# A change to a kernel

A Trainium2 kernel in Tile for eight cores. Each change is traced through the code before it is run; then its result is given, and at the end why.

## The inputs

From the reference program:

~~~python
D_MODEL = 1024
BATCH = 1
SEQ = 512
DEPTH = 2
CHUNK = 64
HEAD_DIM = 64
A_HEADS = 8
A_LEFT_CHUNKS = 8
A_BAND = (A_LEFT_CHUNKS + 1) * CHUNK
REL_CLIP = 128
A_WIDTH = A_HEADS * HEAD_DIM
B_HEADS = 8
B_KV_HEADS = 2
B_WINDOW = 128
B_LEFT_CHUNKS = B_WINDOW // CHUNK - 1
B_BAND = (B_LEFT_CHUNKS + 1) * CHUNK
B_WIDTH = B_HEADS * HEAD_DIM
B_KV_WIDTH = B_KV_HEADS * HEAD_DIM
N_BRANCHES = 2
IN_COLS = 3 * A_WIDTH + B_WIDTH + 2 * B_KV_WIDTH + N_BRANCHES * D_MODEL
D_FF = 2816
N_EXPERTS = 8
TOP_K = 2
D_FF_EXPERT = 1408
N_DENSE = (DEPTH + 1) // 2
N_MOE = DEPTH // 2
EPS = 1e-6
NEG_INF = -1e30
kernel_name = "hybrid_chunk_relpos_swa_sink_moe"
_drawn_inputs = setup_float32
def setup_float32(seed: int = 0) -> dict:
    key = jax.random.key(0)
    ks = jax.random.split(key, 20)
    def nrm(k, shape, scale):
        return jax.random.normal(k, shape, jnp.float32) * scale
    return {
        "x": nrm(ks[0], (BATCH, SEQ, D_MODEL), 1.0),
        "norm_mix": 1.0 + nrm(ks[1], (DEPTH, D_MODEL), 0.05),
        "w_in": nrm(ks[2], (DEPTH, D_MODEL, IN_COLS), D_MODEL ** -0.5),
        "b_gate": nrm(ks[3], (DEPTH, N_BRANCHES * D_MODEL), 0.1),
        "rel_bias": nrm(ks[4], (DEPTH, A_HEADS, 2 * REL_CLIP + 1), 0.1),
        "sinks": nrm(ks[5], (DEPTH, B_HEADS), 0.5),
        "w_branch_a": nrm(ks[6], (DEPTH, A_WIDTH, D_MODEL), A_WIDTH ** -0.5),
        "w_branch_b": nrm(ks[7], (DEPTH, B_WIDTH, D_MODEL), B_WIDTH ** -0.5),
        "w_out": nrm(ks[8], (DEPTH, D_MODEL, D_MODEL), D_MODEL ** -0.5),
        "norm_ffn": 1.0 + nrm(ks[9], (DEPTH, D_MODEL), 0.05),
        "ffn_w_gate": nrm(ks[10], (N_DENSE, D_MODEL, D_FF), D_MODEL ** -0.5),
        "ffn_w_up": nrm(ks[11], (N_DENSE, D_MODEL, D_FF), D_MODEL ** -0.5),
        "ffn_w_down": nrm(ks[12], (N_DENSE, D_FF, D_MODEL), D_FF ** -0.5),
        "w_router": nrm(ks[13], (N_MOE, D_MODEL, N_EXPERTS), D_MODEL ** -0.5),
        "moe_w_gate": nrm(ks[14], (N_MOE, N_EXPERTS, D_MODEL, D_FF_EXPERT), D_MODEL ** -0.5),
        "moe_w_up": nrm(ks[15], (N_MOE, N_EXPERTS, D_MODEL, D_FF_EXPERT), D_MODEL ** -0.5),
        "moe_w_down": nrm(ks[16], (N_MOE, N_EXPERTS, D_FF_EXPERT, D_MODEL), D_FF_EXPERT ** -0.5),
        "norm_final": 1.0 + nrm(ks[17], (D_MODEL,), 0.05),
    }
def setup_float32(seed=0):
    import zlib
    import numpy as np
    out = dict(_drawn_inputs(seed))
    spreads = {}
    factors = {'b_gate': 3.989, 'rel_bias': 2.921, 'sinks': 3.804}
    for name, (base, spread) in spreads.items():
        noise = np.random.default_rng([zlib.crc32(name.encode()), seed]).standard_normal(out[name].shape)
        drawn = base * np.exp(spread * noise) if base else spread * noise
        out[name] = __import__('jax').numpy.asarray(drawn.astype(out[name].dtype))
    for name, factor in factors.items():
        out[name] = (out[name] * factor).astype(out[name].dtype)
    return out
def setup_inputs():
    return {k: jnp.asarray(v).astype(jnp.bfloat16) for k, v in setup_float32(0).items()}
~~~

## The kernel

This version passes the check below.

~~~python
from concourse import mybir, bass
from concourse.masks import make_identity
from concourse.kernels.custom_comms.mesh import tile_mesh_allgather_device, tile_mesh_alltoall_device
BF = mybir.dt.bfloat16
F16 = mybir.dt.float16
F32 = mybir.dt.float32
ACT = mybir.ActivationFunctionType
OP = mybir.AluOpType
AX = mybir.AxisListType
G = [list(range(8))]
W8 = ("core_a", "core_b", "hbm")
C = 160
EPS = 1e-6
NEG = -1e30
def input_shard_spec():
    return {
        "x": (None, W8, None),
        "rel_bias": (None, W8, None),
        "sinks": (None, W8),
        "ffn_w_gate": (None, None, W8),
        "ffn_w_up": (None, None, W8),
        "ffn_w_down": (None, W8, None),
        "moe_w_gate": (None, W8, None, None),
        "moe_w_up": (None, W8, None, None),
        "moe_w_down": (None, W8, None, None),
    }
def kernel(tc, ins, outs):
    nc = tc.nc
    pool, sp = nc.gpsimd, nc.sync
    NOSYNC = mybir.DependencyInfo(mybir.DependencyClass.NoSync, mybir.DependencyReason.DATA)
    SYNC = mybir.DependencyInfo(mybir.DependencyClass.Sync, mybir.DependencyReason.DATA)
    class InOrder:
        def __init__(self, eng):
            self.eng, self.prev = eng, None
        def __getattr__(self, name):
            if name in ("dma_start", "partition_id"):
                return getattr(self.eng, name)
            def call(*a, **k):
                m = getattr(self.eng, name)(*a, **k)
                if not hasattr(m, "ins"):
                    return m
                if self.prev is not None:
                    tc.add_manual_dep(m.ins, self.prev.ins.name, NOSYNC, reason="order")
                self.prev = m
                return m
            return call
    pe, dve, act = InOrder(nc.tensor), InOrder(nc.vector), InOrder(nc.scalar)
    with tc.sbuf_pool(name="wts", bufs=1) as wp, tc.sbuf_pool(name="cst", bufs=1) as cp, \
            tc.sbuf_pool(name="wrk", bufs=1) as sb, tc.psum_pool(name="ps", bufs=8) as pp, \
            tc.tile_pool(name="dr", bufs=1, space=bass.MemoryType.DRAM) as dp:
        def psum(shape=(128, 512), dt=F32):
            return pp.tile(list(shape), dt, name="ps", tag="ps")
        LNEXP = "natural_log_exp_and_others"
        pid = sp.partition_id()
        xs = cp.tile([64, 1024], BF, name="xs")
        act.dma_start(out=xs[:], in_=ins["x"][0])
        act.preload_act_table_set(LNEXP)
        gstg = cp.tile([44, 128], BF, name="gstg")
        act.dma_start(out=gstg[0:16], in_=ins["norm_mix"].rearrange("l (k p) -> (l k) p", p=128))
        act.dma_start(out=gstg[16:32], in_=ins["norm_ffn"].rearrange("l (k p) -> (l k) p", p=128))
        act.dma_start(out=gstg[32:40], in_=ins["norm_final"].rearrange("(k p) -> k p", p=128))
        sp.dma_start(out=gstg[40:44], in_=ins["b_gate"].rearrange("l (b r) -> (l b) r", b=2)[:, bass.ds(pid * 128, 128)])
        wqk, wv, wgt, wab, wo = [], [], [], [], []
        hist = []
        anchor = [None]
        def ld(out, in_):
            d = sp.dma_start(out=out, in_=in_)
            if len(hist) >= 3:
                tc.add_manual_dep(d.ins, hist[-3].ins.name, SYNC, reason="pace")
            if hist:
                tc.add_manual_dep(d.ins, hist[-1].ins.name, NOSYNC, reason="order")
            if anchor[0] is not None:
                tc.add_manual_dep(d.ins, anchor[0].ins.name, SYNC, reason="window")
                anchor[0] = None
            hist.append(d)
        def load_qkv(l):
            wqk.append(wp.tile([128, 8, 256], BF, name=f"wqk{l}", tag="wqk"))
            wv.append(wp.tile([128, 8, 128], BF, name=f"wv{l}", tag="wv"))
            win = ins["w_in"][l].rearrange("(k p) c -> p k c", p=128)
            for t, c0, src in (
                (wqk[l], 0, pid * 64), (wqk[l], 64, pid * 64 + 1536),
                (wqk[l], 128, pid * 64 + 512), (wqk[l], 192, (pid // 4) * 64 + 2048),
                (wv[l], 0, pid * 64 + 1024), (wv[l], 64, (pid // 4) * 64 + 2176),
            ):
                ld(t[:, :, c0:c0 + 64], win[:, :, bass.ds(src, 64)])
        def load_g(l):
            wgt.append(wp.tile([128, 8, 256], BF, name=f"wgt{l}", tag="wgt"))
            win = ins["w_in"][l].rearrange("(k p) c -> p k c", p=128)
            for b in range(2):
                for h in range(2):
                    ld(wgt[l][:, 4 * h:4 * h + 4, b * 128:(b + 1) * 128], win[:, 4 * h:4 * h + 4, bass.ds(pid * 128 + (2304 + b * 1024), 128)])
        def load_ab(l):
            wab.append(wp.tile([128, 8, 1024], BF, name=f"wab{l}", tag="wab"))
            for h in range(4):
                for b, n in ((0, "w_branch_a"), (1, "w_branch_b")):
                    ld(wab[l][64 * b:64 * b + 64, 2 * h:2 * h + 2], ins[n][l].rearrange("(r p) d -> p r d", p=64)[:, 2 * h:2 * h + 2])
        def load_o(l, hs):
            if len(wo) <= l:
                wo.append(wp.tile([128, 8, 1024], BF, name=f"wo{l}", tag="wo"))
            for h in hs:
                ld(wo[l][:, h:h + 1], ins["w_out"][l].rearrange("(k p) d -> p k d", p=128)[:, h:h + 1])
        ffw = wp.tile([128, 11 * 1024], BF, name="ffw", tag="ffmd")
        fg = ffw[:, 0:2816].rearrange("p (k c) -> p k c", k=8)
        fu = ffw[:, 2816:5632].rearrange("p (k c) -> p k c", k=8)
        fd = ffw[:, 5632:8704].rearrange("p (k c) -> p k c", k=3)
        def load_fgu():
            for h in range(2):
                for t, n in ((fg, "ffn_w_gate"), (fu, "ffn_w_up")):
                    ld(t[:, 4 * h:4 * h + 4], ins[n][0].rearrange("(k p) c -> p k c", p=128)[:, 4 * h:4 * h + 4])
        def load_fd():
            ld(fd[:, 0:1], ins["ffn_w_down"][0, 0:128].rearrange("(f p) d -> p f d", p=128))
            ld(fd[:, 1:2], ins["ffn_w_down"][0, 128:256].rearrange("(f p) d -> p f d", p=128))
            ld(fd[0:96, 2], ins["ffn_w_down"][0, 256:352])
        mg = wp.tile([128, 8, 1408], BF, name="mg")
        mu = wp.tile([128, 8, 1408], BF, name="mu")
        def load_gu(ch):
            for n, t in (("moe_w_gate", mg), ("moe_w_up", mu)):
                a, b = ((0, 256), (256, 512), (512, 768), (768, 1024), (1024, 1408))[ch]
                for h in range(2):
                    ld(t[:, 4 * h:4 * h + 4, a:b], ins[n][0, 0].rearrange("(k p) c -> p k c", p=128)[:, 4 * h:4 * h + 4, a:b])
        def load_md():
            md = wp.tile([128, 11, 1024], BF, name="md", tag="ffmd")
            mdv = ins["moe_w_down"][0, 0].rearrange("(k p) c -> p k c", p=128)
            for f in range(0, 11, 2):
                ld(md[:, f:f + 2], mdv[:, f:f + 2]) if f < 10 else ld(md[:, 10:11], mdv[:, 10:11])
            return md
        load_qkv(0)
        idb = cp.tile([128, 128], BF, name="idb")
        make_identity(nc, idb[:])
        rbt = cp.tile([1, 2, 257], BF, name="rbt")
        pool.dma_start(out=rbt[:], in_=ins["rel_bias"].rearrange("l o c -> o l c"))
        snk = cp.tile([128, 2], BF, name="snk")
        pool.dma_start(out=snk[:], in_=ins["sinks"].rearrange("l o -> o l").to_broadcast([128, 2]))
        ones = cp.tile([128, 128], BF, name="ones")
        dve.memset(ones[:], 1.0)
        epst = cp.tile([128, 1], F32, name="epst")
        dve.memset(epst[:], EPS)
        wz = cp.tile([128, 512], BF, name="wz")
        dve.memset(wz[:], 0.0)
        def warm(n, cols=512):
            if n:
                ps = psum()
                for _ in range(n):
                    pe.matmul(ps[:, 0:cols], ones[:], wz[:, 0:cols], start=True, stop=True, skip_group_check=True)
        xT = [sb.tile([128, 4, 64], F32, name=f"xT{c}", bufs=2) for c in range(2)]
        xps = psum((128, 8, 64), BF)
        for k in range(8):
            pe.transpose(xps[:, k], xs[:, k * 128:(k + 1) * 128], idb[0:64, 0:64])
        for c in range(2):
            dve.tensor_copy(xT[c][:], xps[:, 4 * c:4 * c + 4])
        gps = psum((128, 44), BF)
        pe.transpose(gps[:], gstg[:], idb[0:44, 0:44])
        gn = cp.tile([128, 44], F32, name="gn")
        dve.tensor_copy(gn[:], gps[:])
        bh = cp.tile([128, 4], F32, name="bh")
        dve.tensor_scalar(bh[:], gps[:, 40:44], 0.5, None, OP.mult)
        def rel_tables():
            crow = cp.tile([1, 2, 128], BF, name="crow")
            extt = cp.tile([1, 2, 384], BF, name="extt")
            d_ = dve.tensor_copy(extt[:, :, 0:257], rbt[:])
            for l in range(2):
                d_ = dve.tensor_copy(extt[:, l, 257:384], rbt[:, l, 256:257].to_broadcast([1, 127]))
                d_ = dve.tensor_copy(crow[:, l], rbt[:, l, 256:257].to_broadcast([1, 128]))
            dT = cp.tile([128, 2, 256], BF, name="dT")
            with nc.allow_non_contiguous_dma(reason="toeplitz"):
                e = extt[:]
                for l in range(2):
                    src = bass.AP(tensor=e.tensor, offset=e.offset + 1 + 384 * l, ap=[list(e.ap[0]), [1, 128], [1, 256]])
                    act.dma_start(out=dT[:, l], in_=src)
            return dT, crow
        tabs = []
        def rms(xh, gi, tok=False, w=(0, 0, 0)):
            warm(w[0])
            ps = psum((128, 64))
            xg, sqs = [], []
            for c in range(2):
                sq = sb.tile([128, 4, 64], BF, name="sq", bufs=2)
                act.activation(sq[:], xh[c][:], ACT.Square)
                sqs.append(sq)
            for c in range(2):
                t = sb.tile([128, 4, 64], F32, name="xg", bufs=2)
                dve.tensor_tensor(t[:], xh[c][:], gn[:, gi * 8 + 4 * c:gi * 8 + 4 * c + 4].unsqueeze(2).to_broadcast([128, 4, 64]), OP.mult)
                xg.append(t)
            if gi == 0:
                tabs.extend(rel_tables())
            lps = None
            if tok:
                lps = psum((64, 8))
            for c in range(2):
                for k in range(4):
                    pe.matmul(ps[:], ones[:], sqs[c][:, k], start=(c == 0 and k == 0), stop=(c == 1 and k == 3))
                warm(w[1 + c])
            if tok:
                p1 = psum((64, 1))
                for c in range(2):
                    for k in range(4):
                        pe.matmul(p1[:], sqs[c][:, k], ones[:, 0:1], start=(c == 0 and k == 0), stop=(c == 1 and k == 3))
                for k in range(8):
                    pe.matmul(lps[:], xg[k // 4][:, k % 4], wr32[:, k], start=(k == 0), stop=(k == 7))
            ln = sb.tile([128, 64], F32, name="ln")
            act.activation(ln[:], ps[:], ACT.Ln, bias=epst[:], scale=1.0 / 1024)
            rb = sb.tile([128, 64], F32, name="rb")
            act.activation(rb[:], ln[:], ACT.Exp, scale=-0.5)
            hT = [sb.tile([128, 4, 64], F16, name="hT", bufs=2) for c in range(2)]
            for c in range(4):
                dve.tensor_tensor(hT[c // 2][:, 2 * (c % 2):2 * (c % 2) + 2], xg[c // 2][:, 2 * (c % 2):2 * (c % 2) + 2], rb[:].unsqueeze(1).to_broadcast([128, 2, 64]), OP.mult)
            if not tok:
                return hT
            l1 = sb.tile([64, 1], F32, name="l1")
            act.activation(l1[:], p1[:], ACT.Ln, bias=epst[0:64], scale=1.0 / 1024)
            r1 = sb.tile([64, 1], F32, name="r1")
            act.activation(r1[:], l1[:], ACT.Exp, scale=-0.5)
            return hT, lps, r1
        def xchg(pairs, pat=None, a2a=False, sizes=None):
            with tc.collective(replica_groups=G, shared_outs=[p[0] for p in pairs], sems=len(pairs)) as cc:
                for i, p in enumerate(pairs):
                    d, s_ = p[0], p[1]
                    pt, aa, sz = p[2] if len(p) > 2 else (pat, a2a, sizes)
                    kw = {"rearrange" if aa else "repeat": pt}
                    inc = cc.remote_dma_broadcast_einops(d, s_, remote_sem=cc.sems[i], sizes=sz, **kw)
                    cc.wait_inc(cc.sems[i], inc, acquire=[d])
        def gather_h(hT):
            hAt = sb.tile([128, 4, 8, 2, 64], F16, name="hA")
            hA = [hAt[:, c] for c in range(4)]
            xchg([(hA[c].rearrange("p r k t -> p r (k t)"), hT[c // 2][:, 2 * (c % 2):2 * (c % 2) + 2].rearrange("p k t -> p (k t)")) for c in range(4)], "R p f -> S p R f")
            return hA
        def r8(ap):
            return ap.rearrange("p (r t) -> p r t", r=8)
        def table(name):
            act.preload_act_table_set(name)
        hT = rms(xT, 0, w=(1, 0, 6))
        table("exp_and_others")
        hA0 = gather_h(hT)
        wr = cp.tile([128, 8, 8], BF, name="wr")
        d_ = act.dma_start(out=wr[:], in_=ins["w_router"][0].rearrange("(k p) e -> p k e", p=128))
        tc.add_manual_dep(d_.ins, dve.prev.ins.name, SYNC, reason="late")
        idh = cp.tile([128, 128], F16, name="idh")
        d_ = dve.tensor_copy(idh[:], idb[:])
        onesr = cp.tile([1, 256], BF, name="onesr")
        dve.memset(onesr[:], 1.0)
        dT, crow = tabs
        iof = cp.tile([128, 128], F32, name="iof")
        pool.iota(iof[:], [[1, 128]], base=-127, channel_multiplier=1, allow_small_or_imprecise_dtypes=True)
        jdb = cp.tile([128, 128], BF, name="jdb")
        dve.tensor_scalar(jdb[:], iof[:], 0.0, None, OP.is_equal)
        it = cp.tile([128, 192], F32, name="it")
        pool.iota(it[:], [[-1, 192]], base=64, channel_multiplier=1, allow_small_or_imprecise_dtypes=True)
        it2 = cp.tile([128, 192], F32, name="it2")
        dve.tensor_scalar(it2[:], it[:], -1.0, None, OP.mult)
        dve.tensor_tensor(it2[:], it2[:], it[:], OP.max)
        sl8 = cp.tile([128, 8], F32, name="sl8")
        for h in range(8):
            dve.memset(sl8[:, h:h + 1], -(2.0 ** -(h + 1)))
        slope = cp.tile([128, 1], F32, name="slope")
        pidv = dve.partition_id()
        dve.tensor_copy(slope[:], sl8[:, bass.ds(pidv, 1)])
        bB = []
        for l in range(2):
            t = cp.tile([128, 193], BF, name=f"bB{l}")
            dve.tensor_scalar(t[:, 0:192], it2[:], slope[:], None, OP.mult)
            dve.memset(t[0:64, 128:192], NEG)
            dve.memset(t[64:128, 0:64], NEG)
            d_ = dve.tensor_copy(t[:, 192:193], snk[:, l:l + 1])
            bB.append(t)
        PB = [cp.tile([128, 257], F16, name=f"PB{i}") for i in range(3)]
        for t in PB:
            dve.memset(t[:, 0:64], 0.0)
        for l in range(2):
            dve.memset(dT[0:64, l, 0:64], NEG)
        itc = cp.tile([128, 256], F16, name="itc")
        pool.iota(itc[:, 0:128], [[1, 128]], base=-1000, channel_multiplier=0, allow_small_or_imprecise_dtypes=True)
        pool.iota(itc[:, 128:256].rearrange("p (g c) -> p g c", g=4), [[0, 4], [1, 32]], base=-872, channel_multiplier=0, allow_small_or_imprecise_dtypes=True)
        iop = cp.tile([128, 128], F32, name="iop")
        pool.iota(iop[:], [[1, 128]], base=0, channel_multiplier=-1, allow_small_or_imprecise_dtypes=True)
        ltri = cp.tile([128, 128], BF, name="ltri")
        dve.tensor_scalar(ltri[:], iop[:], 0.0, None, OP.is_gt)
        ite = cp.tile([64, 8], F32, name="ite")
        pool.iota(ite[:], [[1, 8]], base=0, channel_multiplier=0, allow_small_or_imprecise_dtypes=True)
        def mixer(l, xT, hA):
            SB = {}
            bank = [psum() for _ in range(5)]
            place = {(0, 3): (0, 0), (0, 2): (1, 0), (0, 0): (1, 384), (0, 1): (2, 0),
                     (1, 3): (3, 0), (1, 0): (3, 193), (1, 2): (4, 0), (1, 1): (4, 193)}
            seen = set()
            def bias_mm(bk, c0, n, lhsT, rhs):
                pe.matmul(bank[bk][:, c0:c0 + n], lhsT, rhs, start=bk not in seen, stop=False, skip_group_check=True)
                seen.add(bk)
            order = [(0, 3), (1, 3), (0, 2), (1, 2), (0, 1), (1, 1), (0, 0), (1, 0)]
            def biases():
                for hd, i in order:
                    bk, c0 = place[(hd, i)]
                    if hd == 0:
                        n = 128 * (i + 1)
                        if i >= 2:
                            bias_mm(bk, c0, 128 * (i - 1), crow[:, l], onesr[:, 0:128 * (i - 1)])
                        if i >= 1:
                            bias_mm(bk, c0 + 128 * (i - 1), 128, dT[:, l, 128:256], jdb[:])
                        bias_mm(bk, c0 + 128 * i, 128, dT[:, l, 0:128], jdb[:])
                        SB[(hd, i)] = (bank[bk], c0, n, n, 0)
                    else:
                        n = 128 if i == 0 else 192
                        bias_mm(bk, c0, n + 1, idb[:], bB[l][:, 192 - n:193])
                        SB[(hd, i)] = (bank[bk], c0, n, n + 1, 0 if i == 0 else 128 * i - 64)
            if l == 1:
                biases()
                warm(4)
            else:
                warm(3)
            qps, kps, vps_ = psum(), psum(), psum()
            for c in range(4):
                for ps, w in ((qps, wqk[l][:, :, 0:128]), (kps, wqk[l][:, :, 128:256])):
                    for k in range(2):
                        mm = pe.matmul(r8(ps[:]), w[:, 2 * c + k], hA[c][:, :, k], start=(c == 0 and k == 0), stop=(c == 3 and k == 1))
                        anchor[0] = anchor[0] or mm
            for c in range(8):
                pe.matmul(r8(vps_[:]), wv[l][:, c, 0:128], hA[c // 2][:, :, c % 2], start=(c == 0), stop=(c == 7))
            if l == 0:
                biases()
            load_g(l)
            load_ab(l)
            load_o(l, range(0, 4))
            qT = sb.tile([128, 512], F16, name="qT")
            kT = sb.tile([128, 512], F16, name="kT")
            vT = sb.tile([128, 512], F16, name="vT")
            act.activation(qT[:], qps[:], ACT.Copy, scale=0.125)
            dve.tensor_copy(kT[:], kps[:])
            act.copy(vT[:, 0:256], vps_[:, 0:256])
            dve.tensor_copy(vT[:, 256:512], vps_[:, 256:512])
            for hd, i in order:
                bk, c0, n, nn, k0 = SB[(hd, i)]
                p0 = 64 * hd
                pe.matmul(bk[:, c0:c0 + n], qT[p0:p0 + 64, 128 * i:128 * i + 128], kT[p0:p0 + 64, k0:k0 + n], start=False, stop=True, skip_group_check=True)
            v = sb.tile([128, 4, 128], F16, name="v")
            vps = psum((128, 4, 128), F16)
            for t in range(4):
                pe.transpose(vps[:, t], vT[:, t * 128:(t + 1) * 128], idh[:])
            gT = sb.tile([128, 8, 2, 64], F16, name="gT")
            gg = sb.tile([128, 8, 2, 64], F16, name="gg")
            gps = [None, None]
            def gate_mm(z):
                b, k = z // 8, z % 8
                if k == 0:
                    gps[b] = psum()
                pe.matmul(r8(gps[b][:]), wgt[l][:, k, b * 128:(b + 1) * 128], hA[k // 2][:, :, k % 2], start=(k == 0), stop=(k == 7))
            def gate_act(b):
                act.activation(gT[:, :, b], r8(gps[b][:]), ACT.Tanh, bias=bh[:, 2 * l + b:2 * l + b + 1], scale=0.5)
            y = sb.tile([128, 8, 64], F16, name="y")
            N = len(order)
            nmx, sm, P, dg, PT, blk = {}, {}, {}, {}, {}, {}
            def R(z):
                if z >= N:
                    return
                bk, c0, n, nn, k0 = SB[order[z]]
                nmx[z] = sb.tile([128, 1], F32, name="nmx", bufs=8)
                dve.tensor_reduce(nmx[z][:], bk[:, c0:c0 + nn], AX.X, OP.max, negate=True)
            def E(z):
                if z >= N:
                    return
                bk, c0, n, nn, k0 = SB[order[z]]
                hd, i = order[z]
                P[z] = sb.tile([128, 512], F16, name="P", bufs=3)[:] if hd == 0 else PB[(z // 2) % 3][:, 64:257] if i else PB[(z // 2) % 3][:, 128:257]
                sm[z] = sb.tile([128, 1], F32, name="sm", bufs=8)
                act.activation(P[z][:, 0:nn], bk[:, c0:c0 + nn], ACT.Exp, bias=nmx[z][:], accum_out=sm[z][:])
            def D(z):
                rs = sb.tile([128, 1], F32, name="rs", bufs=8)
                dve.reciprocal(rs[:], sm[z][:])
                dg[z] = sb.tile([128, 128], F16, name="dg", bufs=4)
                dve.tensor_scalar(dg[z][:], idh[:], rs[:], None, OP.mult)
            def T(z):
                hd, i = order[z]
                pt = psum()
                PT[z] = sb.tile([128, 512], F16, name="PT", bufs=3)
                if hd == 0:
                    src, js = P[z], list(range(i + 1))
                elif i:
                    src, js = PB[(z // 2) % 3], [i - 1, i]
                else:
                    src, js = P[z], [0]
                for c, j in enumerate(js):
                    pe.matmul(pt[:, c * 128:(c + 1) * 128], src[:, c * 128:(c + 1) * 128], dg[z][:], start=True, stop=True, skip_group_check=True)
                n = 128 * len(js)
                if hd == 0:
                    act.copy(PT[z][:, 0:n], pt[:, 0:n])
                else:
                    dve.tensor_copy(PT[z][:, 0:n], pt[:, 0:n])
                blk[z] = js
            def V(z):
                hd, i = order[z]
                p0 = 64 * hd
                for c, j in enumerate(blk[z]):
                    pe.matmul(yps[p0:p0 + 64, 128 * i:128 * i + 128], v[:, j, p0:p0 + 64], PT[z][:, c * 128:(c + 1) * 128],
                              start=(c == 0), stop=(c == len(blk[z]) - 1), skip_group_check=True)
            def Y(i0, i1):
                return dve.tensor_copy(y[:, 2 * i0:2 * i1].rearrange("p s t -> p (s t)"), yps[:, 128 * i0:128 * i1])
            R(0)
            R(1)
            E(0)
            R(2)
            E(1)
            R(3)
            for z in range(6):
                gate_mm(z)
            act.copy(v[:], vps[:])
            D(0)
            E(2)
            D(1)
            E(3)
            yps = psum()
            for z in range(N):
                T(z)
                if z + 2 < N:
                    D(z + 2)
                gate_mm(6 + z)
                R(z + 4)
                E(z + 4)
                if z >= 1:
                    V(z - 1)
            gate_act(0)
            V(N - 1)
            gate_mm(14)
            gate_mm(15)
            warm(4)
            Y(1, 4)
            yl = Y(0, 1)
            gate_act(1)
            table(LNEXP)
            yg = sb.tile([128, 8, 64], F16, name="yg")
            xchg([(yg[:], y[:]), (gg[:].rearrange("p r b t -> p r (b t)"), gT[:].rearrange("p r b t -> p r (b t)"))], "R P S F -> S P R F", a2a=True)
            anchor[0] = yl
            load_o(l, range(4, 8))
            if l == 0:
                load_fgu()
            else:
                load_gu(2)
                load_gu(3)
            GR = ((0, 4), (4, 2), (6, 2))
            pab = {}
            mT = [sb.tile([128, n, 64], F16, name=f"mT{g}") for g, (j0, n) in enumerate(GR)]
            for g, (j0, n) in enumerate(GR):
                psa, psb = psum((128, n, 64)), psum((128, n, 64))
                for j in range(n):
                    for r in range(8):
                        for b, ps in ((0, psa), (1, psb)):
                            pe.matmul(ps[:, j], wab[l][64 * b:64 * b + 64, r, (j0 + j) * 128:(j0 + j + 1) * 128], yg[64 * b:64 * b + 64, r], start=(r == 0), stop=(r == 7))
                t0 = sb.tile([128, n, 64], F32, name="t0", tag=f"t0{g}")
                t1 = sb.tile([128, n, 64], F32, name="t1", tag=f"t1{g}")
                dve.scalar_tensor_tensor(t0[:], gg[:, j0:j0 + n, 0], 1.0, psa[:], OP.add, OP.mult)
                dve.scalar_tensor_tensor(t1[:], gg[:, j0:j0 + n, 1], 1.0, psb[:], OP.add, OP.mult)
                dve.tensor_tensor(mT[g][:], t0[:], t1[:], OP.add)
            po = [psum((128, 4, 64)) for _ in range(2)]
            for g, (j0, n) in enumerate(GR):
                for jh in range(2):
                    for k in range(n):
                        for j in range(4):
                            pe.matmul(po[jh][:, j], wo[l][:, j0 + k, (4 * jh + j) * 128:(4 * jh + j + 1) * 128], mT[g][:, k],
                                      start=(g == 0 and k == 0 and j == 0), stop=(g == 2 and k == n - 1), skip_group_check=True)
            xn = []
            for c in range(2):
                x_ = sb.tile([128, 4, 64], F32, name=f"xT{c}", bufs=2)
                dve.scalar_tensor_tensor(x_[:], po[c][:], 0.5, xT[c][:], OP.mult, OP.add)
                xn.append(x_)
            return xn
        CH = ((0, 4), (4, 2), (6, 2))
        def scatter_sum(part, xT):
            snd = [sb.tile([128, 8, n, 64], F16, name=f"snd{c}") for c, (j0, n) in enumerate(CH)]
            rc = [sb.tile([128, 8, n * 64], F16, name=f"rc{c}") for c, (j0, n) in enumerate(CH)]
            for c, (j0, n) in enumerate(CH):
                for j in range(j0, j0 + n):
                    ps = psum()
                    part(j, ps)
                    dst, srcp = snd[c][:, :, j - j0], ps[:].rearrange("p (s t) -> p s t", s=8)
                    if j == 7:
                        act.copy(dst[:, 0:4], srcp[:, 0:4])
                        dve.tensor_copy(dst[:, 4:8], srcp[:, 4:8])
                    elif j % 2 == 0:
                        act.copy(dst, srcp)
                    else:
                        dve.tensor_copy(dst, srcp)
            xchg([(rc[c][:], snd[c][:].rearrange("p s j t -> p s (j t)")) for c in range(len(CH))], "R P S F -> S P R F", a2a=True)
            xn = [sb.tile([128, 4, 64], F32, name=f"xT{c}", bufs=2) for c in range(2)]
            for c, (j0, n) in enumerate(CH):
                ps = psum((128, n, 64))
                for r in range(8):
                    pe.matmul(ps[:].rearrange("p k t -> p (k t)"), idh[:], rc[c][:, r], start=(r == 0), stop=(r == 7))
                a = j0 % 4
                dve.tensor_tensor(xn[j0 // 4][:, a:a + n], ps[:], xT[j0 // 4][:, a:a + n], OP.add)
            return xn
        xT = mixer(0, xT, hA0)
        wr32 = cp.tile([128, 8, 8], F32, name="wr32")
        hT = rms(xT, 2, w=(2, 2, 2))
        table("silu_and_others")
        hA = gather_h(hT)
        warm(7)
        aT = sb.tile([128, 3, 512], F16, name="aT")
        FT = ((0, 128), (1, 128), (2, 96))
        pgu = {(f, b): psum() for f, m in FT for b in range(2)}
        for c in range(4):
            for f, m in FT:
                for b, w in ((0, fg), (1, fu)):
                    for k in range(2):
                        m_ = pe.matmul(r8(pgu[f, b][0:m]), w[:, 2 * c + k, f * 128:f * 128 + m], hA[c][:, :, k], start=(c == 0 and k == 0), stop=(c == 3 and k == 1))
                        anchor[0] = anchor[0] or m_
        load_fd()
        load_qkv(1)
        load_gu(0)
        load_gu(1)
        for f, m in FT:
            sg = sb.tile([128, 512], F16, name="sg", bufs=2)
            a_ = act.activation(sg[0:m], pgu[f, 0][0:m], ACT.Silu)
            dve.tensor_tensor(aT[0:m, f], pgu[f, 1][0:m], sg[0:m], OP.mult)
        table(LNEXP)
        dve.tensor_copy(wr32[:], wr[:])
        def part(j, ps):
            for f, m in FT:
                pe.matmul(ps[:], fd[0:m, f, j * 128:(j + 1) * 128], aT[0:m, f], start=(f == 0), stop=(f == 2))
        xT = scatter_sum(part, xT)
        hT = rms(xT, 1, w=(0, 2, 2))
        table("exp_and_others")
        hA = gather_h(hT)
        xT = mixer(1, xT, hA)
        hT, lps, r1 = rms(xT, 3, tok=True, w=(0, 2, 2))
        lg = sb.tile([64, 8], F32, name="lg")
        dve.tensor_copy(lg[:], lps[:])
        m8 = sb.tile([64, 8], F32, name="m8")
        i8 = sb.tile([64, 8], mybir.dt.uint32, name="i8")
        dve.max_with_indices(m8[:], i8[:], lg[:])
        df = sb.tile([64, 1], F32, name="df")
        dve.tensor_tensor(df[:], m8[:, 1:2], m8[:, 0:1], OP.subtract)
        i8f = sb.tile([64, 8], F32, name="i8f")
        dve.tensor_copy(i8f[:], i8[:])
        htk = [sb.tile([64, 512], F16, name=f"htk{c}") for c in range(2)]
        hps = [psum((64, 512), F16) for c in range(2)]
        for c in range(2):
            for k in range(4):
                pe.transpose(hps[c][:, k * 128:(k + 1) * 128], hT[c][:, k], idh[:])
        act.copy(htk[0][:], hps[0][:])
        dve.tensor_copy(htk[1][:], hps[1][:])
        ex = sb.tile([64, 1], F32, name="ex")
        act.activation(ex[:], df[:], ACT.Exp, scale=r1[:])
        table("silu_and_others")
        den = sb.tile([64, 1], F32, name="den")
        dve.tensor_scalar(den[:], ex[:], 1.0, None, OP.add)
        w2 = sb.tile([64, 2], F32, name="w2")
        dve.reciprocal(w2[:, 0:1], den[:])
        dve.tensor_tensor(w2[:, 1:2], ex[:], w2[:, 0:1], OP.mult)
        cb1 = sb.tile([64, 8], F32, name="cb1")
        dve.tensor_scalar(cb1[:], ite[:], i8f[:, 0:1], w2[:, 0:1], OP.is_equal, OP.mult)
        cb2 = sb.tile([64, 8], F32, name="cb2")
        dve.tensor_scalar(cb2[:], ite[:], i8f[:, 1:2], w2[:, 1:2], OP.is_equal, OP.mult)
        cb = sb.tile([64, 8], F32, name="cb")
        dve.tensor_tensor(cb[:], cb1[:], cb2[:], OP.add)
        cw = sb.tile([128, 4, 1], F32, name="cw")
        hG = [sb.tile([128, 4, 512], F16, name=f"hG{c}", tag=("rc0", "snd0")[c]) for c in range(2)]
        pg = ("R (a b) f -> S (R b) a f", False, {"b": 16, "a": 4})
        xchg([(hG[0][:], htk[0][:], pg), (cw[:], cb[:].unsqueeze(2), ("R (a b) S f -> S (R b) a f", True, {"b": 16, "a": 4})), (hG[1][:], htk[1][:], pg)])
        warm(5)
        mk = sb.tile([128, 4], BF, name="mk")
        cwv = cw[:].rearrange("p a o -> p (a o)")
        dve.tensor_scalar(mk[:], cwv, 0.0, None, OP.is_gt)
        msh = sb.tile([128, 4], BF, name="msh")
        dve.memset(msh[:, 0:1], 0.0)
        dve.tensor_copy(msh[:, 1:2], mk[:, 0:1])
        dve.tensor_tensor(msh[:, 2:3], msh[:, 1:2], mk[:, 1:2], OP.add)
        dve.tensor_tensor(msh[:, 3:4], msh[:, 2:3], mk[:, 2:3], OP.add)
        pps = psum((128, 4))
        pe.matmul(pps[:], ltri[:], mk[:], start=True, stop=False)
        pe.matmul(pps[:], ones[:], msh[:], start=False, stop=True)
        posm = sb.tile([128, 4], F32, name="posm")
        dve.scalar_tensor_tensor(posm[:], mk[:], -1000.0, pps[:], OP.mult, OP.add)
        S = sb.tile([128, 4, 256], F16, name="S")
        for a in range(4):
            dve.tensor_scalar(S[:, a], itc[:], posm[:, a:a + 1], None, OP.is_equal)
        hg = sb.tile([128, 8, C], F16, name="hg")
        warm(3)
        first = None
        for k0, kn in ((0, 2), (2, 2), (4, 2), (6, 2)):
            ps = psum((128, 2, C))
            for k in range(k0, k0 + kn):
                for a in range(4):
                    m = pe.matmul(ps[:, k - k0], hG[k // 4][:, a, (k % 4) * 128:(k % 4 + 1) * 128], S[:, a, 0:C], start=(a == 0), stop=(a == 3))
                    first = first or m
            if k0 % 4 == 0:
                dve.tensor_copy(hg[:, k0:k0 + kn], ps[:])
            else:
                act.copy(hg[:, k0:k0 + kn], ps[:])
        anchor[0] = first
        load_gu(4)
        md = load_md()
        def make_STw():
            dgw = sb.tile([128, 4, 128], F16, name="dgw")
            for a in range(4):
                dve.tensor_scalar(dgw[:, a], idh[:], cwv[:, a:a + 1], None, OP.mult)
            STw = sb.tile([128, 2, 512], F16, name="STw")
            for s in range(2):
                ps = psum()
                for a in range(4):
                    pe.matmul(ps[:, a * 128:(a + 1) * 128], S[:, a, s * 128:s * 128 + 128], dgw[:, a], start=True, stop=True, skip_group_check=True)
                dve.tensor_copy(STw[:, s].rearrange("p (s a b) -> p a s b", a=4, b=16), ps[:].rearrange("p (a s b) -> p a s b", a=4, b=16))
            return STw
        aM = sb.tile([128, 11, C], F16, name="aM")
        for f in range(11):
            ps = psum((128, 2, C))
            for b, w in ((0, mg), (1, mu)):
                for k in range(8):
                    pe.matmul(ps[:, b], w[:, k, f * 128:(f + 1) * 128], hg[:, k], start=(k == 0), stop=(k == 7))
            sg = sb.tile([128, 512], F16, name="sg", bufs=2)
            a_ = act.activation(sg[:, 0:C], ps[:, 0], ACT.Silu)
            dve.tensor_tensor(aM[:, f], ps[:, 1], sg[:, 0:C], OP.mult)
            if f == 1:
                STw = make_STw()
        table(LNEXP)
        ys2 = sb.tile([128, 512], F16, name="ys2")
        ps4 = [psum() for _ in range(4)]
        for f2 in range(6):
            for h in range(2):
                for fp in range(2):
                    f = 2 * f2 + fp
                    if f < 11:
                        g = 2 * h + fp
                        pe.matmul(ps4[g][32 * g:32 * g + 32], aM[:, f, 128:160], md[:, f, h * 512:(h + 1) * 512], start=(f < 2), stop=(f >= 9), skip_group_check=True)
        for g in range(4):
            if g % 2:
                dve.tensor_copy(ys2[32 * g:32 * g + 32], ps4[g][32 * g:32 * g + 32])
            else:
                act.copy(ys2[32 * g:32 * g + 32], ps4[g][32 * g:32 * g + 32])
        ys = sb.tile([128, 1024], F16, name="ys")
        for h in range(2):
            ps = psum()
            for f in range(11):
                pe.matmul(ps[:], aM[:, f, 0:128], md[:, f, h * 512:(h + 1) * 512], start=(f == 0), stop=(f == 10))
            if h == 0:
                dve.tensor_copy(ys[:, 0:512], ps[:])
            else:
                act.copy(ys[:, 512:1024], ps[:])
        def partm(j, ps):
            h = j // 4
            pe.matmul(ps[:], ys[:, j * 128:(j + 1) * 128], STw[:, 0], start=True, stop=False)
            pe.matmul(ps[:], ys2[64 * h:64 * h + 64, (j % 4) * 128:(j % 4 + 1) * 128], STw[64 * h:64 * h + 64, 1], start=False, stop=True)
        xT = scatter_sum(partm, xT)
        fT = rms(xT, 4, w=(0, 2, 2))
        ov = outs[0][0].rearrange("(r t) (h f) -> h t r f", r=8, h=2)
        fo = [sb.tile([64, 512], BF, name=f"fo{c}") for c in range(2)]
        ops = [psum((64, 512)) for c in range(2)]
        for c in range(2):
            for k in range(4):
                pe.matmul(ops[c][:, k * 128:(k + 1) * 128], fT[c][:, k], idh[:], start=True, stop=True, skip_group_check=True)
        act.copy(fo[0][:], ops[0][:])
        dve.tensor_copy(fo[1][:], ops[1][:])
        og = [sb.tile([64, 8, 512], BF, name=f"og{c}", tag=("hA", "aM")[c]) for c in range(2)]
        xchg([(og[c][:], fo[c][:]) for c in range(2)], "R p f -> S p R f")
        for h in range(2):
            sp.dma_start(out=ov[h], in_=og[h][:])
~~~

## The check

Each version is built for the chip and then run in the instruction-level simulator with its race detector on. The run must end, and the outputs must be finite and agree with the reference within bounds. A version can fail by a data race, a semaphore race, a deadlock, NaN or inf, wrong values, a read of memory that it has not written, or a refusal by the build. The simulator fills memory that was never written with NaN and refuses most reads of bytes that still belong to an earlier tile. Tile gives a tile its slot at its first write; tiles of one tag take their slots in the order in which the code first writes them, while other ready work may be reordered; a deadlock over slots is found when the kernel is built.

## Change 1, to the kernel above

~~~diff
--- before.py
+++ after.py
@@ -485,6 +485,20 @@
                 a = j0 % 4
                 dve.tensor_tensor(xn[j0 // 4][:, a:a + n], ps[:], xT[j0 // 4][:, a:a + n], OP.add)
             return xn
+        def finish_out(xT):
+            fT = rms(xT, 4, w=(0, 2, 2))
+            ov = outs[0][0].rearrange("(r t) (h f) -> h t r f", r=8, h=2)
+            fo = [sb.tile([64, 512], BF, name=f"fo{c}") for c in range(2)]
+            ops = [psum((64, 512)) for c in range(2)]
+            for c in range(2):
+                for k in range(4):
+                    pe.matmul(ops[c][:, k * 128:(k + 1) * 128], fT[c][:, k], idh[:], start=True, stop=True, skip_group_check=True)
+            act.copy(fo[0][:], ops[0][:])
+            dve.tensor_copy(fo[1][:], ops[1][:])
+            og = [wo[1][0:64, 4 * c:4 * c + 4].rearrange("p a (b f) -> p (a b) f", b=2) for c in range(2)]
+            xchg([(og[c], fo[c][:]) for c in range(2)], "R p f -> S p R f")
+            for h in range(2):
+                sp.dma_start(out=ov[h], in_=og[h])
         xT = mixer(0, xT, hA0)
         wr32 = cp.tile([128, 8, 8], F32, name="wr32")
         hT = rms(xT, 2, w=(2, 2, 2))
@@ -549,27 +563,29 @@
         dve.tensor_scalar(cb2[:], ite[:], i8f[:, 1:2], w2[:, 1:2], OP.is_equal, OP.mult)
         cb = sb.tile([64, 8], F32, name="cb")
         dve.tensor_tensor(cb[:], cb1[:], cb2[:], OP.add)
-        cw = sb.tile([128, 4, 1], F32, name="cw")
-        hG = [sb.tile([128, 4, 512], F16, name=f"hG{c}", tag=("rc0", "snd0")[c]) for c in range(2)]
+        cwa = sb.tile([128, 4, 8], F32, name="cwa")
+        hGt = sb.tile([128, 2, 4, 512], F16, name="hG", tag="hA")
+        hG = [hGt[:, c] for c in range(2)]
         pg = ("R (a b) f -> S (R b) a f", False, {"b": 16, "a": 4})
-        xchg([(hG[0][:], htk[0][:], pg), (cw[:], cb[:].unsqueeze(2), ("R (a b) S f -> S (R b) a f", True, {"b": 16, "a": 4})), (hG[1][:], htk[1][:], pg)])
+        xchg([(hG[0], htk[0][:], pg), (cwa[:], cb[:], ("R (a b) e -> S (R b) a e", False, {"b": 16, "a": 4})), (hG[1], htk[1][:], pg)])
         warm(5)
+        cwv_ = sb.tile([128, 4], F32, name="cwv")
+        cwv = cwv_[:]
         mk = sb.tile([128, 4], BF, name="mk")
-        cwv = cw[:].rearrange("p a o -> p (a o)")
-        dve.tensor_scalar(mk[:], cwv, 0.0, None, OP.is_gt)
-        msh = sb.tile([128, 4], BF, name="msh")
-        dve.memset(msh[:, 0:1], 0.0)
-        dve.tensor_copy(msh[:, 1:2], mk[:, 0:1])
-        dve.tensor_tensor(msh[:, 2:3], msh[:, 1:2], mk[:, 1:2], OP.add)
-        dve.tensor_tensor(msh[:, 3:4], msh[:, 2:3], mk[:, 2:3], OP.add)
+        own = cwa[:, :, bass.ds(pidv, 1)].rearrange("p a o -> p (a o)")
+        dve.tensor_scalar(mk[:], own, 0.0, None, OP.is_gt)
         pps = psum((128, 4))
-        pe.matmul(pps[:], ltri[:], mk[:], start=True, stop=False)
-        pe.matmul(pps[:], ones[:], msh[:], start=False, stop=True)
+        pe.matmul(pps[:], ltri[:], mk[:], start=True, stop=False, skip_group_check=True)
+        for a in range(3):
+            pe.matmul(pps[:, a + 1:4], ones[:], mk[:, a:a + 1].to_broadcast([128, 3 - a]), start=False, stop=(a == 2), skip_group_check=True)
         posm = sb.tile([128, 4], F32, name="posm")
         dve.scalar_tensor_tensor(posm[:], mk[:], -1000.0, pps[:], OP.mult, OP.add)
         S = sb.tile([128, 4, 256], F16, name="S")
         for a in range(4):
             dve.tensor_scalar(S[:, a], itc[:], posm[:, a:a + 1], None, OP.is_equal)
+        dve.tensor_copy(cwv, own)
+        mka = sb.tile([128, 32], BF, name="mka")
+        dve.tensor_scalar(mka[:], cwa[:].rearrange("p a e -> p (a e)"), 0.0, None, OP.is_gt)
         hg = sb.tile([128, 8, C], F16, name="hg")
         warm(3)
         first = None
@@ -583,6 +599,14 @@
                 dve.tensor_copy(hg[:, k0:k0 + kn], ps[:])
             else:
                 act.copy(hg[:, k0:k0 + kn], ps[:])
+        cps = psum((128, 32))
+        pe.matmul(cps[:], ones[:], mka[:], start=True, stop=True)
+        cnt8 = sb.tile([128, 8], F32, name="cnt8")
+        dve.tensor_reduce(cnt8[:], cps[:].rearrange("p (a e) -> p e a", a=4), AX.X, OP.add)
+        cnt1 = sb.tile([128, 1], F32, name="cnt1")
+        dve.tensor_reduce(cnt1[:], cnt8[:], AX.X, OP.max)
+        cnt = sb.tile([1, 1], mybir.dt.int32, name="cnt")
+        dve.tensor_copy(cnt[:], cnt1[0:1])
         anchor[0] = first
         load_gu(4)
         md = load_md()
@@ -609,44 +633,67 @@
             if f == 1:
                 STw = make_STw()
         table(LNEXP)
-        ys2 = sb.tile([128, 512], F16, name="ys2")
-        ps4 = [psum() for _ in range(4)]
-        for f2 in range(6):
+        top = nc.values_load(cnt[0:1, 0:1], min_val=0, max_val=512)
+        def fresh():
+            pe.prev = dve.prev = act.prev = None
+        fresh()
+        with tc.If(top <= C, preferred_fallthrough_block=True) as br:
+            ys2 = sb.tile([128, 512], F16, name="ys2")
+            ps4 = [psum() for _ in range(4)]
+            for f2 in range(6):
+                for h in range(2):
+                    for fp in range(2):
+                        f = 2 * f2 + fp
+                        if f < 11:
+                            g = 2 * h + fp
+                            pe.matmul(ps4[g][32 * g:32 * g + 32], aM[:, f, 128:160], md[:, f, h * 512:(h + 1) * 512], start=(f < 2), stop=(f >= 9), skip_group_check=True)
+            for g in range(4):
+                if g % 2:
+                    dve.tensor_copy(ys2[32 * g:32 * g + 32], ps4[g][32 * g:32 * g + 32])
+                else:
+                    act.copy(ys2[32 * g:32 * g + 32], ps4[g][32 * g:32 * g + 32])
+            ys = sb.tile([128, 1024], F16, name="ys")
             for h in range(2):
-                for fp in range(2):
-                    f = 2 * f2 + fp
-                    if f < 11:
-                        g = 2 * h + fp
-                        pe.matmul(ps4[g][32 * g:32 * g + 32], aM[:, f, 128:160], md[:, f, h * 512:(h + 1) * 512], start=(f < 2), stop=(f >= 9), skip_group_check=True)
-        for g in range(4):
-            if g % 2:
-                dve.tensor_copy(ys2[32 * g:32 * g + 32], ps4[g][32 * g:32 * g + 32])
-            else:
-                act.copy(ys2[32 * g:32 * g + 32], ps4[g][32 * g:32 * g + 32])
-        ys = sb.tile([128, 1024], F16, name="ys")
-        for h in range(2):
-            ps = psum()
-            for f in range(11):
-                pe.matmul(ps[:], aM[:, f, 0:128], md[:, f, h * 512:(h + 1) * 512], start=(f == 0), stop=(f == 10))
-            if h == 0:
-                dve.tensor_copy(ys[:, 0:512], ps[:])
-            else:
-                act.copy(ys[:, 512:1024], ps[:])
-        def partm(j, ps):
-            h = j // 4
-            pe.matmul(ps[:], ys[:, j * 128:(j + 1) * 128], STw[:, 0], start=True, stop=False)
-            pe.matmul(ps[:], ys2[64 * h:64 * h + 64, (j % 4) * 128:(j % 4 + 1) * 128], STw[64 * h:64 * h + 64, 1], start=False, stop=True)
-        xT = scatter_sum(partm, xT)
-        fT = rms(xT, 4, w=(0, 2, 2))
-        ov = outs[0][0].rearrange("(r t) (h f) -> h t r f", r=8, h=2)
-        fo = [sb.tile([64, 512], BF, name=f"fo{c}") for c in range(2)]
-        ops = [psum((64, 512)) for c in range(2)]
-        for c in range(2):
-            for k in range(4):
-                pe.matmul(ops[c][:, k * 128:(k + 1) * 128], fT[c][:, k], idh[:], start=True, stop=True, skip_group_check=True)
-        act.copy(fo[0][:], ops[0][:])
-        dve.tensor_copy(fo[1][:], ops[1][:])
-        og = [sb.tile([64, 8, 512], BF, name=f"og{c}", tag=("hA", "aM")[c]) for c in range(2)]
-        xchg([(og[c][:], fo[c][:]) for c in range(2)], "R p f -> S p R f")
-        for h in range(2):
-            sp.dma_start(out=ov[h], in_=og[h][:])
+                ps = psum()
+                for f in range(11):
+                    pe.matmul(ps[:], aM[:, f, 0:128], md[:, f, h * 512:(h + 1) * 512], start=(f == 0), stop=(f == 10))
+                if h == 0:
+                    dve.tensor_copy(ys[:, 0:512], ps[:])
+                else:
+                    act.copy(ys[:, 512:1024], ps[:])
+            def partm(j, ps):
+                h = j // 4
+                pe.matmul(ps[:], ys[:, j * 128:(j + 1) * 128], STw[:, 0], start=True, stop=False)
+                pe.matmul(ps[:], ys2[64 * h:64 * h + 64, (j % 4) * 128:(j % 4 + 1) * 128], STw[64 * h:64 * h + 64, 1], start=False, stop=True)
+            finish_out(scatter_sum(partm, xT))
+        fresh()
+        with br.Else():
+            hd_ = wab[1][:, 0:4].rearrange("p a b -> p (a b)").bitcast(F16).rearrange("p (k t) -> p k t", k=8)
+            for k in range(8):
+                ps = psum()
+                for a in range(4):
+                    pe.matmul(ps[:, a * 128:(a + 1) * 128], hG[k // 4][:, a, (k % 4) * 128:(k % 4 + 1) * 128], idh[:], start=True, stop=True, skip_group_check=True)
+                act.copy(hd_[:, k], ps[:])
+            aD = wgt[1][:].rearrange("p k c -> p (k c)").bitcast(F16)[:, 0:1408].rearrange("p (f s) -> p f s", f=11)
+            yd = [wab[1][:, 4 + a].bitcast(F16) for a in range(4)]
+            act.preload_act_table_set("silu_and_others")
+            for a in range(4):
+                for f in range(11):
+                    ps = psum((128, 2, 128))
+                    for b, w in ((0, mg), (1, mu)):
+                        for k in range(8):
+                            pe.matmul(ps[:, b], w[:, k, f * 128:(f + 1) * 128], hd_[:, k, a * 128:(a + 1) * 128], start=(k == 0), stop=(k == 7))
+                    sg = sb.tile([128, 512], F16, name="sg", bufs=2)
+                    act.activation(sg[:, 0:128], ps[:, 0], ACT.Silu)
+                    dve.tensor_tensor(aD[:, f], ps[:, 1], sg[:, 0:128], OP.mult)
+                for h in range(2):
+                    ps = psum()
+                    for f in range(11):
+                        pe.matmul(ps[:], aD[:, f], md[:, f, h * 512:(h + 1) * 512], start=(f == 0), stop=(f == 10))
+                    dve.tensor_scalar(yd[a][:, h * 512:(h + 1) * 512], ps[:], cwv[:, a:a + 1], None, OP.mult)
+            table(LNEXP)
+            def partd(j, ps):
+                for a in range(4):
+                    pe.matmul(ps[:].rearrange("p (s a b) -> p a s b", a=4, b=16)[:, a], yd[a][:, j * 128:(j + 1) * 128], idh[:].rearrange("p (s b) -> p s b", b=16), start=True, stop=True, skip_group_check=True)
+            finish_out(scatter_sum(partd, xT))
+        fresh()
~~~

### Trace

1. The diff, in order.
- `finish_out(xT)` wraps the tail (rms, transposes, gather, store). `og` moves from tags `hA` and `aM` to two views of `wo[1]`.
- `cw` [128,4,1] becomes `cwa` [128,4,8], a gather instead of an all-to-all. `hG` moves from tags `rc0`/`snd0` to one tile on tag `hA`.
- `mk` reads `own`, a register-indexed slice of `cwa`. `msh` is replaced by three broadcast matmuls into `pps`.
- `cwv` becomes a tile, copied after the `S` loop. `mka`, `cps`, `cnt8`, `cnt1` and `cnt` are new.
- `top` is loaded, and the down projection sits in `tc.If(top <= C)`. A dense `Else` uses views of `wab[1]` and `wgt[1]`. `fresh()` clears the order chains.

2. `og` views. `wo[1][0:64, 4*c:4*c+4]` is [64,4,1024]; with `b=2` it is [64,8,512], equal to `S p R f` with p=64, R=8, f=512. c=0 takes rows 0 to 3 and c=1 takes rows 4 to 7, so they are disjoint. Could a peer write while `wo[1]` still feeds matmuls? Its last readers are the `po` matmuls of `mixer(1, ...)`. The views are in `shared_outs`, and between those matmuls and this gather lie two complete exchanges that need every core's later data. No later tile takes tag `wo`. Closed.

3. `hG` on tag `hA`. Bytes per partition: 2·4·512·2 = 8192, against hA's 4·8·2·64·2 = 8192. The preceding hA tile is last read by `gate_mm(15)` in mixer 1, well before `htk` exists, and no later tile uses `hA`, so the `Else` branch may still read `hG`. The `aM` tag shrinks from 8192 to 11·160·2 = 3520 bytes, while the new tiles are tens to hundreds of bytes. Space falls.

4. Gather of `cb`. The source is [64,8], with partition a·16+b; the destination is partition R·16+b, column a, then e. This is the same token layout as `hG`. On core r, `own` picks column r, which the removed all-to-all used to deliver. `pidv` comes from `dve.partition_id()`, and both readers of `own` run on the vector engine. `own` has steps 8 (a) and a size-1 dim; the merge leaves four elements of step 8, a legal vector input in SBUF.

5. Prefix sums. `pps[:]` starts with `ltri` over `mk`, four columns. a=0 adds total(mk0) to columns 1..3, a=1 adds total(mk1) to 2..3, and a=2 adds total(mk2) to column 3. Column 3 therefore receives mk0+mk1+mk2, as `msh[:,3]` gave. Only the first has `start=True`, so the later writes find their bits set and add, as the Trainium skill's PSUM page states for `has_written`. The stop flag falls on a=2, over column 3 only; that page says it has no observable effect on the chip, and `skip_group_check=True` is given. Values match.

6. Is `cwv` written before its first read? `dve.tensor_copy(cwv, own)` precedes `make_STw`, which reads it at f==1, and the `Else` branch comes later. `mk` and `mka` take `own` and `cwa` directly. Closed.

7. Count. `mka` is ordered (a e), 32 columns. The ones matmul sums 128 partitions, giving count[a,e] on every partition. The view `p e a` reduces a, giving eight expert counts, and a second reduction takes the maximum. The operands are PSUM to SBUF in fp32, with one PSUM input. Counts up to 512 are exact, and the int32 cast writes partition 0, the one loaded. `min_val=0, max_val=512` covers the range.

8. Could cores take different branches and hang in the exchanges? `cwa` is gathered, so all eight cores hold identical values; `mka` and `cnt` contain no core index. All branch alike. The tested bound equals the capacity, C = 160.

9. Order chains across the branch. A manual dependency from inside a block to an instruction outside it would be dubious; `fresh()` sets the three `prev` to None before `If`, before `Else` and after. Data dependencies are still tracked by tile. `InOrder` defines no setter, so the assignment works. `fresh()` emits nothing, so `Else` directly follows its `If`. No `ld` call occurs inside either branch, and `anchor[0]` was consumed by `load_gu(4)`.

10. Slots inside the branches. In `If`, 4 banks for `ps4`, then single banks, as previously. `xT{c}` has `bufs=2`: the mixer output and the new tile; `Else` needs a second new tile after the `If` one is released, while the old one stays live. `snd`, `rc`, `fo`, `ys` have one slot; each tile of `If` has all its readers within `If`. `rc0` and `snd0` no longer wait for `hG`. No cycle appears.

11. Semaphores of the conditional exchanges. Each branch opens its own `tc.collective` contexts, and the waits use increments returned by the same context. Both branches hold two exchanges, of three and two pairs. How the untaken branch's counters are reconciled is not printed; no printed line shows two increments meeting one wait.

12. `Else` shapes. `hd_`: 4·1024 = 4096 = 8·512 fp16. `aD`: 1408 = 11·128 of 2048. `yd[a]`: 1024 each in rows 4..7, disjoint from `hd_`. k=0, a=0: lhsT [128 tokens,128 features] by identity gives features by tokens; k=7, a=3 fills columns 384..511. a=0 runs f=0..10 into `aD`, then two output halves; a=3 ends in row 7. `partd` writes columns (s,a,b), and partition s·16+b of block a is that token. Four `start=True` writes to disjoint columns clear bits and not data. Silu is loaded first and LNEXP restored before rms.

13. Activation tables in `If`: LNEXP is loaded ahead, and Copy, Square, Ln, Exp follow. The Trainium skill says a copy is in every set. The output stores in both branches hit the same rows, but only one branch executes.

14. Weighing. No printed line yields a fault. The riskiest new access is the conditional exchange; the gathered `cwa`, from which every core computes the same `top`, closes divergence. The remaining doubt is the builder's handling of collectives inside a conditional block, where a semaphore or build fault would come first. The forecast is a pass.

Verdict before the run: it passes the check (chance of passing: 68 in 100).

### Result

The version passed the check.

## Why change 1 passed

A near version deadlocked:

~~~text
concourse.bass_interp.DeadlockException: Deadlock detected!
Tile rc0_2034 (needed by I-2070, InstRemoteDMABroadcastHostgenTriggerAnt from kernel.py::215) is waiting for a slot of tag 'rc0' (without tag= or offset=, a tile's tag is its name) of pool 'wrk' (bufs=1); all of that tag's slots are held by hG0_1620.
Tile snd0_2031 (needed by I-2040, InstTensorCopy from kernel.py::39) is waiting for a slot of tag 'snd0' (without tag= or offset=, a tile's tag is its name) of pool 'wrk' (bufs=1); all of that tag's slots are held by hG1_1621.
If the tiles on a line above must be live at the same time, raise bufs= for their tag or give some of them another tag.
[cut]
~~~

From that version to this one (the hunks that bear on the fault; one other is left out):

~~~diff
--- before.py
+++ after.py
@@ -496,8 +496,8 @@
             act.copy(fo[0][:], ops[0][:])
             dve.tensor_copy(fo[1][:], ops[1][:])
-            og = [sb.tile([64, 8, 512], BF, name=f"og{c}", tag=("hA", "aM")[c]) for c in range(2)]
-            xchg([(og[c][:], fo[c][:]) for c in range(2)], "R p f -> S p R f")
+            og = [wo[1][0:64, 4 * c:4 * c + 4].rearrange("p a (b f) -> p (a b) f", b=2) for c in range(2)]
+            xchg([(og[c], fo[c][:]) for c in range(2)], "R p f -> S p R f")
             for h in range(2):
-                sp.dma_start(out=ov[h], in_=og[h][:])
+                sp.dma_start(out=ov[h], in_=og[h])
         xT = mixer(0, xT, hA0)
         wr32 = cp.tile([128, 8, 8], F32, name="wr32")
@@ -565,7 +565,8 @@
         dve.tensor_tensor(cb[:], cb1[:], cb2[:], OP.add)
         cwa = sb.tile([128, 4, 8], F32, name="cwa")
-        hG = [sb.tile([128, 4, 512], F16, name=f"hG{c}", tag=("rc0", "snd0")[c]) for c in range(2)]
+        hGt = sb.tile([128, 2, 4, 512], F16, name="hG", tag="hA")
+        hG = [hGt[:, c] for c in range(2)]
         pg = ("R (a b) f -> S (R b) a f", False, {"b": 16, "a": 4})
-        xchg([(hG[0][:], htk[0][:], pg), (cwa[:], cb[:], ("R (a b) e -> S (R b) a e", False, {"b": 16, "a": 4})), (hG[1][:], htk[1][:], pg)])
+        xchg([(hG[0], htk[0][:], pg), (cwa[:], cb[:], ("R (a b) e -> S (R b) a e", False, {"b": 16, "a": 4})), (hG[1], htk[1][:], pg)])
         warm(5)
         cwv_ = sb.tile([128, 4], F32, name="cwv")
@@ -668,5 +669,5 @@
         fresh()
         with br.Else():
-            hd_ = sb.tile([128, 8, 512], F16, name="hd_", tag="hA")
+            hd_ = wab[1][:, 0:4].rearrange("p a b -> p (a b)").bitcast(F16).rearrange("p (k t) -> p k t", k=8)
             for k in range(8):
                 ps = psum()
~~~

The place most easily broken is the life of `hG`. In the unchanged kernel its last reads are the `hg` matmuls, so tags `rc0` and `snd0` were free before the last `scatter_sum`. The dense arm adds a later reader: under `br.Else()`, `hG[k // 4][:, a, ...]` feeds the `hd_` matmuls, so `hG` stays live past the whole `If` arm, which comes first. That arm's `scatter_sum` needs `snd0` and `rc0`, each with one slot.

In the near version `hG` sat on those tags. Its message names that cycle: `rc0_2034` (I-2070) waits for a slot held by `hG0_1620`, and `snd0_2031` (I-2040) for one held by `hG1_1621`. The rule, from the message, is that a tag's slot is not reused until its tile is released.

Here `hGt` has `tag="hA"`, and nothing later asks for that tag: `og` became views of `wo[1]` and `hd_` a view of `wab[1]`. Left on `hA`, the `If` arm's `og` would likely wait for `hG` in the same way, and `hd_` for the tile it is computed from; neither mix was run. The tiles viewed, `wo[1]` and `wab[1]`, are last read as weights in `mixer(1, ...)`.

On a chip. No chip run of this version is shown, and a pass in the simulator leaves that open.

The trace in hindsight. Step 3 decided it: `hG` takes 8192 bytes, equal to the `hA` tile, and "no later tile uses `hA`", so `Else` may still read it. Step 10 adds that `rc0` and `snd0` no longer wait for `hG`, which is the near version's fault.

Step 11 rested on left-out lines, the reconciling of the untaken arm. It is settled: a dependent inside an arm waits for that arm's count, and the join pads the other arms up to the largest. The pass also settles step 14's doubt about the builder accepting collectives in an arm. Step 12 checked shapes of the `wab[1]` and `wgt[1]` views but not where those two tiles are last read as weights, which is in `mixer(1, ...)`. No printed output shows which arm ran.

To carry over. When an added `Else` arm reads a tile made before the `If`, check every tag that the `If` arm allocates against that tile's tag, since the tile stays live through the whole first arm.
